# A change to a kernel

A Trainium2 kernel in raw Bass. Each change is traced through the code before it is run; then its result is given, and at the end why.

## The inputs

From the reference program:

~~~python
D_MODEL = 1024
BATCH = 1
SEQ = 256
DEPTH = 2
MIX = D_MODEL // 2
MOBA_HEAD_DIM = 64
MOBA_HEADS = MIX // MOBA_HEAD_DIM
MOBA_BLOCK = 256
MOBA_TOPK = 3
Q_BLOCK = 128
ROPE_THETA = 500000.0
ROPE_DIMS = MOBA_HEAD_DIM // 4
GLA_HEADS = 4
GLA_DK = MIX // 2
GLA_DV = MIX
GLA_GATE_RANK = 16
GLA_TAU = 16.0
GLA_CHUNK = 64
MLSTM_HEADS = 4
MLSTM_DQK = MIX
MLSTM_DV = MIX
MLSTM_CONV = 4
MLSTM_CHUNK = 64
N_BRANCHES = 3
D_FF = ((8 * D_MODEL // 3 + 255) // 256) * 256
N_EXPERTS = 8
TOP_K = 2
MOE_BLOCK = 256
EPS = 1e-6
IN_LAYOUT = (
    ('moba_q', MIX), ('moba_k', MIX), ('moba_v', MIX),
    ('gla_q', GLA_DK), ('gla_k', GLA_DK), ('gla_v', GLA_DV),
    ('gla_a', GLA_GATE_RANK), ('gla_r', GLA_DV),
    ('mlstm_q', MLSTM_DQK), ('mlstm_k', MLSTM_DQK), ('mlstm_v', MLSTM_DV),
    ('mlstm_i', MLSTM_HEADS), ('mlstm_f', MLSTM_HEADS), ('mlstm_o', MLSTM_DV),
    ('merge_gate', N_BRANCHES * D_MODEL),
)
N_IN = sum(size for _, size in IN_LAYOUT)
def setup_inputs(seed: int = 0) -> dict:
    key = jax.random.key(seed)
    ks = jax.random.split(key, 26)
    f32 = jnp.float32
    def nrm(k, shape, scale):
        return jax.random.normal(k, shape, f32) * scale
    n_dense = (DEPTH + 1) // 2
    n_moe = DEPTH // 2
    f_off = _col_offset('mlstm_f')
    b_in = nrm(ks[3], (DEPTH, N_IN), 0.02)
    b_in = b_in.at[:, f_off:f_off + MLSTM_HEADS].add(jnp.linspace(3.0, 6.0, MLSTM_HEADS))
    return {
        'x': nrm(ks[0], (BATCH, SEQ, D_MODEL), 1.0),
        'attn_norm_g': 1.0 + nrm(ks[1], (DEPTH, D_MODEL), 0.02),
        'w_in': nrm(ks[2], (DEPTH, D_MODEL, N_IN), D_MODEL ** -0.5),
        'b_in': b_in,
        'mlstm_conv_w': nrm(ks[4], (DEPTH, MLSTM_CONV, 2 * MLSTM_DQK), MLSTM_CONV ** -0.5),
        'mlstm_conv_b': nrm(ks[5], (DEPTH, 2 * MLSTM_DQK), 0.02),
        'gla_gate_w': nrm(ks[6], (DEPTH, GLA_GATE_RANK, GLA_DK), GLA_GATE_RANK ** -0.5),
        'gla_gate_b': nrm(ks[7], (DEPTH, GLA_DK), 0.02),
        'gla_norm_g': 1.0 + nrm(ks[8], (DEPTH, GLA_DV), 0.02),
        'w_up_moba': nrm(ks[9], (DEPTH, MIX, D_MODEL), MIX ** -0.5),
        'w_up_gla': nrm(ks[10], (DEPTH, MIX, D_MODEL), MIX ** -0.5),
        'w_up_mlstm': nrm(ks[11], (DEPTH, MIX, D_MODEL), MIX ** -0.5),
        'w_o': nrm(ks[12], (DEPTH, D_MODEL, D_MODEL), D_MODEL ** -0.5),
        'ffn_norm_g': 1.0 + nrm(ks[13], (DEPTH, D_MODEL), 0.02),
        'ffn_w_gate': nrm(ks[14], (n_dense, D_MODEL, D_FF), D_MODEL ** -0.5),
        'ffn_w_up': nrm(ks[15], (n_dense, D_MODEL, D_FF), D_MODEL ** -0.5),
        'ffn_w_down': nrm(ks[16], (n_dense, D_FF, D_MODEL), D_FF ** -0.5),
        'router_w': nrm(ks[17], (n_moe, D_MODEL, N_EXPERTS), D_MODEL ** -0.5),
        'router_b': nrm(ks[18], (n_moe, N_EXPERTS), 0.01),
        'moe_w_gate': nrm(ks[19], (n_moe, N_EXPERTS, D_MODEL, D_FF), D_MODEL ** -0.5),
        'moe_w_up': nrm(ks[20], (n_moe, N_EXPERTS, D_MODEL, D_FF), D_MODEL ** -0.5),
        'moe_w_down': nrm(ks[21], (n_moe, N_EXPERTS, D_FF, D_MODEL), D_FF ** -0.5),
        'final_norm_g': 1.0 + nrm(ks[22], (D_MODEL,), 0.02),
    }
def setup_inputs(seed=0):
    import zlib
    import numpy as np
    out = dict(_drawn_inputs(seed))
    spreads = {}
    factors = {'mlstm_conv_b': 8.0, 'gla_gate_b': 4.468, 'final_norm_g': 2.832}
    for name, (base, spread) in spreads.items():
        noise = np.random.default_rng([zlib.crc32(name.encode()), seed]).standard_normal(out[name].shape)
        drawn = base * np.exp(spread * noise) if base else spread * noise
        out[name] = jnp.asarray(drawn.astype(out[name].dtype))
    for name, factor in factors.items():
        out[name] = (out[name] * factor).astype(out[name].dtype)
    return out
~~~

## The kernel

This version passes the check below. Parts that the changes do not touch are left out, as marked.

~~~python
import numpy as np
def program(nc, x, w_in, b_in, cols_d, w_small_d, gate_w, w_up, w_o, ffn_gate, ffn_up, ffn_down,
            router_d, router_b, moe_gate, moe_up, moe_down, ffn_norm_g, final_g, rope_d, out):
    import concourse.bass as bass
    from concourse import mybir
    from contextlib import ExitStack
    f32, f32r, bf16 = mybir.dt.float32, mybir.dt.float32r, mybir.dt.bfloat16
    i8, i32, u32 = mybir.dt.int8, mybir.dt.int32, mybir.dt.uint32
    ACT, ALU, AX = mybir.ActivationFunctionType, mybir.AluOpType, mybir.AxisListType.X
    P = 128
    T, D = x.shape
    NT = T // P
    L = w_in.shape[0]
    MIX = D // 2
    KT = D // P
    F = ffn_gate.shape[1]
    E = moe_gate.shape[0]
# ... lines 18 to 24 left out
    W = 512
# ... lines 26 to 50 left out
    NF = F // 256
    FFC = 3 * NF
# ... lines 53 to 88 left out
    EXPERT, nexp = {}, [0] * 8
# ... lines 90 to 101 left out
    PRO, EPI = {6: 1, 7: 1}, {6: 2, 7: 2}
    PASS_FILL = [[nfill[b] for b in range(8)]]
# ... lines 104 to 125 left out
    for kind, i, c in FF:
# ... lines 127 to 135 left out
    with ctx:
        def sb(name, shape, dt=f32):
            return ctx.enter_context(nc.sbuf_tensor(name, shape, dt))
        def sem(name):
            return ctx.enter_context(nc.semaphore(name))
# ... lines 141 to 144 left out
        xt = sb("xt", [P, NT, D])
        xn = sb("xn", [P, NT, D])
# ... lines 147 to 150 left out
        ytok = sb("ytok", [P, NT, MIX])
        bias = sb("bias", [P, 3, W])
        tmp = sb("tmp", [P, 3072])
        ident = sb("ident", [P, P])
# ... lines 155 to 161 left out
        ones = sb("ones", [P, 2])
        gw = sb("gw", [16, T])
        st = sb("st", [P, 128])
# ... lines 165 to 202 left out
        lgT = tmp[0:E, 512:512 + T]
        ysb_hi, ysb_lo = hT_hi[:, :, P:2 * P], hT_lo[:, :, P:2 * P]
        selT = yT_hi[:, 0:NT, P:2 * P]
        fin_g = tmp[:, D:2 * D]
# ... lines 207 to 226 left out
        ss, var, y0, nt0 = (st[:, 2 * i:2 * i + 2] for i in range(4))
        ss1, var0 = st[:, 10:12], st[:, 12:14]
        rstds = st[:, 120:128].rearrange("p (q t) -> p q t", t=NT)
        rfin = st[:, 8:10]
        rb = ytok[:, 0, 0:T]
        rcol = ytok[:, 1, 0:T].rearrange("p (t n) -> p t n", t=NT)
# ... lines 233 to 240 left out
        ps = ctx.enter_context(nc.psum_tensor("ps", [P, 8, W], f32))
# ... lines 242 to 247 left out
        drained = [sem(f"bank_drained{i}") for i in range(8)]
# ... lines 249 to 253 left out
        fg_in = sem("norm_gains_in")
        consts = sem("masks_built")
        moe_consts = sem("moe_tables_built")
        pads = sem("conv_pads_zeroed")
# ... lines 258 to 266 stand in the diff
        ws_hi_ready = sem("small_hi_ready")
        ws_ready = sem("small_ready")
        rope_done = sem("rope_done")
        p_ready = sem("probs_ready")
# ... lines 271 to 298 left out
        zeroed = sem("expert_rows_zeroed")
# ... lines 300 to 313 left out
        def moe_fill(pas, e, tag, i):
            b, k = EXPERT[tag, i]
            return b, PASS_FILL[pas][b] + PRO.get(b, 0) + k + e * nexp[b]
        @block.sync
        def _(sp):
# ... lines 319 to 322 left out
            sp.dma_start(cols[:, :, :], cols_d.rearrange("l p n -> p l n")).then_inc(c_in, 16)
# ... lines 324 to 343 left out
            for l in range(L):
                for n in range(2 * NU):
                    g = LAYER_BASE[l] + n
                    if g >= RM:
                        sp.wait_ge(lo_ready, g - RM + 1)
# ... lines 349 to 351 left out
                    for h in range(2):
                        sp.dma_start(v[:, h * k // 2:(h + 1) * k // 2, :], s[:, h * k // 2:(h + 1) * k // 2, :])\
# ... lines 354 to 356 left out
                if l == 0:
                    for n, (kind, i, c) in enumerate(FF):
                        g = 2 * NU + n
                        sp.wait_ge(lo_ready, g - RM + 1)
                        load_ff(slot_raw(g, False), lambda r, q: ffn_gate[r, q], lambda r, q: ffn_up[r, q],
                                lambda r, q: ffn_down[r, q], kind, i, c, raw_in[g % RM])
            sp.wait_ge(lo_ready, MOE_BASE)
            sp.wait_ge(merged_ready, L * NT)
            def moe_loads(pas):
                with sp.Fori(0, E) as e:
                    for j, (kind, i, c) in enumerate(FF):
                        sp.wait_ge(lo_ready, e * FFC + (MOE_BASE + pas * E * FFC + j - RE + 1))
# ... lines 369 to 371 left out
                                moe_in[j % RE])
            moe_loads(0)
            sp.wait_ge(pos_ready, 1)
# ... lines 375 to 384 stand in the diff
            def fence(ins):
                nonlocal built
                ins.then_inc(consts, 1)
                built += 1
                pool.wait_ge(consts, built)
            fence(nc.gpsimd.memset(ident[:, :], 0.0))
            fence(nc.gpsimd.affine_select(out=ident[:, :], in_=ident[:, :], compare_op=ALU.not_equal, fill=1.0,
                                          base=0, pattern=[[-1, P]], channel_multiplier=1))
            pool.dma_start(ws_raw, w_small_d[0]).then_inc(ws_in, 16)
            pool.dma_start(gw[0:16, :], gate_w[0]).then_inc(ws_in, 16)
            pool.dma_start(bias[:, 0, :], b_in[0, OFF["mq"]:OFF["mq"] + W].partition_broadcast(P))\
                .then_inc(bias_in[0], 16)
            pool.dma_start(rope[:, :, :, :], rope_d).then_inc(c2_in, 16)
            nc.gpsimd.memset(ones[:, :], 1.0)
# ... lines 399 to 406 left out
            nc.gpsimd.affine_select(out=v, in_=v, compare_op=ALU.is_ge, fill=-1e30, base=0,
# ... lines 408 to 413 left out
            fence(nc.gpsimd.affine_select(out=sel4[:, :, :], in_=sel4[:, :, :], compare_op=ALU.not_equal, fill=1.0,
                                          base=0, pattern=[[1, 4], [0, P]], channel_multiplier=-1))
# ... lines 416 to 458 left out
            pool.wait_ge(y_ready, 2 * L * NT)
            pool.dma_start(ws_raw[:, 0:KT * E], router_d).then_inc(ws_in, 16)
            pool.dma_start(fin_g, final_g.partition_broadcast(P)).then_inc(fg_in, 16)
            pool.dma_start(ffn_g, ffn_norm_g[L - 1].partition_broadcast(P)).then_inc(fg_in, 16)
            pool.wait_ge(fg_in, 48)
        @block.tensor
        def _(pe):
# ... lines 466 to 476 left out
            def await_drained(l, tag, i=0):
                b, k = FILL[l, tag, i]
                pe.wait_ge(drained[b], k + 1)
# ... lines 480 to 625 left out
            pe.wait_ge(consts, 2)
            for h in range(2):
                norm_transposes(0, h)
            for l in range(L):
# ... lines 630 to 678 left out
                pe.wait_ge(consts, 4)
# ... lines 680 to 743 left out
                if l == 0:
                    def hidden_T(i):
                        for t in range(NT):
                            await_drained(0, f"gu{i}", t)
# ... lines 748 to 753 left out
                    for n, (kind, i, c) in enumerate(FF):
# ... lines 755 to 757 left out
                        elif i == 0:
                            for q in (2 * c, 2 * c + 1):
                                await_drained(0, "fnorm", q)
                        pe.wait_ge(lo_ready, g + 1)
                        s = g % RS
                        if kind == "gu":
                            for t in range(NT):
                                b = claim(0, f"gu{i}", t) if c == 0 else FILL[0, f"gu{i}", t][0]
                                for kk in range(4):
                                    k = 4 * c + kk
                                    for pa, (a, r) in enumerate(for_3):
                                        ins = mm(ps[:, b, :], hT[a][:, k, t * P:(t + 1) * P],
                                                 wsp[r][:, s, kk * W:(kk + 1) * W],
                                                 start=(k == 0 and pa == 0), stop=(k == KT - 1 and pa == 2))
                                if c:
                                    done(ins, 0, f"gu{i}", t)
                                if n == 0 and t == 0:
                                    ffn_transposes(0, 1)
                        else:
                            for h in range(2):
                                for t in range(NT):
                                    q = 2 * h + t
                                    b = claim(0, "acc", q) if i == 0 else FILL[0, "acc", q][0]
                                    for kk in range(2):
                                        for pa, (a, r) in enumerate(for_3):
                                            ins = mm(ps[:, b, :], yT[a][:, 2 * (i % 2) + kk, t * P:(t + 1) * P],
                                                     wsp[r][:, s, kk * D + h * W:kk * D + (h + 1) * W],
                                                     start=(i == 0 and kk == 0 and pa == 0),
                                                     stop=(i == NF - 1 and kk == 1 and pa == 2))
                                    if i == NF - 1:
                                        done(ins, 0, "acc", q)
                                    if i == NF - 1 and q == 2:
                                        norm_transposes(1, 0)
                        if USED[g][0] == "w":
# ... lines 792 to 802 stand in the diff
            done(ins, 1, "logits")
            await_drained(1, "logits")
            b = claim(1, "lgT")
            for t in range(NT):
                ins = nc.tensor.transpose(ps[:, b, t * E:(t + 1) * E], lgT[:, t * P:(t + 1) * P], ident[0:E, 0:E])
            done(ins, 1, "lgT")
# ... lines 809 to 816 left out
            def gather(banks, waits):
                for i in range(2):
                    pe.wait_ge(drained[banks[i]], waits[i])
                    for kk in range(4):
                        k = 4 * i + kk
                        for t in range(NT):
                            ins = mm(ps[:, banks[i], kk * P:(kk + 1) * P], xn[:, t, k * P:(k + 1) * P], sel[:, t, :],
# ... lines 824 to 830 left out
                        ins = mm(ps[:, b, :], selT[:, t, :], y[:, 4 * h:4 * h + 4, :], start=(y is ysb_hi),
                                 stop=(y is ysb_lo))
                    ins.then_inc(full[b], 1)
            def moe_pass(pas):
# ... lines 835 to 841 stand in the diff
                        pe.wait_ge(drained[b], k)
                        return b
                    def hidden_T(i):
                        b, k = moe_fill(pas, e, f"gu{i}", 0)
                        pe.wait_ge(drained[b], k + 1)
                        b = bank(f"hT{i}")
                        for m in range(2):
                            ins = nc.tensor.transpose(ps[:, b, m * P:(m + 1) * P], hid[:, i % 2, m * P:(m + 1) * P],
                                                      ident[:, :])
                        ins.then_inc(full[b], 1)
                    for n, (kind, i, c) in enumerate(FF):
                        if n < 2:
                            pe.wait_ge(drained[6 + n], base[6 + n] + PRO[6 + n] + e * nexp[6 + n])
                        if n == FFC - 1:
                            pe.wait_ge(sel_ready, pas * (E + 1) + 2 + e)
                            fb = [moe_fill(pas, e, "gather", q) for q in range(2)]
                            gather([f[0] for f in fb], [f[1] for f in fb])
                        if kind == "dn":
                            b, k = moe_fill(pas, e, f"hT{i}", 0)
                            pe.wait_ge(drained[b], k + 1)
                        pe.wait_ge(lo_ready, e * FFC + (MOE_BASE + pas * E * FFC + n + 1))
                        s = n % RS
                        if kind == "gu":
                            b = bank(f"gu{i}") if c == 0 else EXPERT[f"gu{i}", 0][0]
                            for kk in range(4):
                                k = 4 * c + kk
                                for pa, (a, r) in enumerate(for_3):
                                    ins = mm(ps[:, b, :], hT[a][:, k, 0:P], wsp[r][:, s, kk * W:(kk + 1) * W],
# ... lines 870 to 872 left out
                        else:
                            for h in range(2):
                                b = bank("acc", h) if i == 0 else EXPERT["acc", h][0]
                                for kk in range(2):
                                    for pa, (a, r) in enumerate(for_3):
                                        ins = mm(ps[:, b, :], yT[a][:, 2 * (i % 2) + kk, 0:P],
                                                 wsp[r][:, s, kk * D + h * W:kk * D + (h + 1) * W],
                                                 start=(i == 0 and kk == 0 and pa == 0),
                                                 stop=(i == NF - 1 and kk == 1 and pa == 2))
                                if i == NF - 1:
# ... lines 883 to 893 stand in the diff
                        if kind == "dn" and i == 4:
                            b = bank("selT")
                            for t in range(NT):
                                nc.tensor.transpose(ps[:, b, t * P:(t + 1) * P], sel[:, t, :], ident[:, :])
# ... lines 898 to 901 left out
                for q in (3, 4, 5):
                    pe.wait_ge(drained[q], base[q] + E * nexp[q])
                for t in range(NT):
                    scatter(t, lambda h: (6 + h, base[6 + h] + PRO[6] + E * nexp[6 + h] + t))
# ... lines 906 to 910 left out
        def _(act):
            copy, A = nc.scalar.copy, nc.scalar.activation
# ... lines 913 to 917 left out
            def await_full(l, tag, i=0):
                b, k = FILL[l, tag, i]
                act.wait_ge(full[b], k + 1)
                return b
            def await_drained(l, tag, i=0):
                b, k = FILL[l, tag, i]
                act.wait_ge(drained[b], k + 1)
# ... lines 925 to 932 left out
            def ahead(l, name, c=1):
                split_to(LAYER_BASE[l] + CPOS[name, c] + 2)
            def squares(h):
                for t in range(NT):
                    c = slice(h * W, (h + 1) * W)
                    A(xn[:, t, c], xt[:, t, c], ACT.Square, accum_out=(ss, ss1)[h][:, t:t + 1]).then_inc(stat, 1)
            def norm_stats():
                q = norms[0]
                norms[0] += 1
                act.wait_ge(statv, q + 1)
                A(nt0, var, ACT.Sqrt).then_inc(stat, 1)
            def hi_of(l, tag, i, dst, gain=None):
                b = await_full(l, tag, i)
# ... lines 946 to 949 left out
                for m in range(2):
                    k = 2 * i + m
                    ins = A(dst[:, k, :], ps[:, b, m * T:(m + 1) * T], ACT.Copy,
                            scale=cols[:, l, gain + k:gain + k + 1])
                ins.then_inc(hi_part, 1)
            def sigmoid_gates(l, name):
                b, h = int(name[1]), int(name.endswith("'"))
                for t in range(NT):
                    await_drained(l, name, t)
                    A(gates[:, h, t, :], gates[:, h, t, :], ACT.Sigmoid).then_inc(gate_ready, 1)
            def conv_head(l, name):
# ... lines 961 to 963 left out
                for m in range(4):
                    v = conv_in[:, u + m, 3:3 + T]
                    ins = A(v, v, ACT.Identity, bias=cols[:, l, C_BL + u + m:C_BL + u + m + 1])
                link(ins)
                for m in range(4):
                    c = C_CW + 4 * (u + m)
# ... lines 970 to 975 stand in the diff
                    hi_of(l, "norm", i, hT_hi, C_AG)
                split_to(LAYER_BASE[l])
                for i in range(2, 4):
                    hi_of(l, "norm", i, hT_hi, C_AG)
# ... lines 980 to 985 stand in the diff
                    await_full(l - 1, "acc", 3)
                copy(ws_hi[:, 0:KT * SW], ws_raw).then_inc(ws_hi_ready, 1)
                ahead(l, "mq")
                ahead(l, "mk")
                ahead(l, "mv")
                for i in range(2):
                    b = await_full(l, "qkT", i)
# ... lines 993 to 997 left out
                A(sc[:, 0, :, :], sc[:, 0, :, :], ACT.Exp, scale=HD ** -0.5).then_inc(p_ready, 1)
                ahead(l, "gr")
                act.wait_ge(sub_ready, 2 * l + 2)
                A(sc[:, 1, :, :], sc[:, 1, :, :], ACT.Exp, scale=HD ** -0.5).then_inc(p_ready, 1)
                ahead(l, "lq")
                conv_head(l, "lq")
                def probs_out(g):
                    for hh in (0, 2):
                        b = await_full(l, f"pT{g}", hh)
# ... lines 1007 to 1011 left out
                await_full(l, "pT0", 3)
# ... lines 1013 to 1019 left out
                A(cumf[0:4, :], cumf[0:4, :], ACT.Ln, bias=1.0).then_inc(lsg2, 1)
# ... lines 1021 to 1025 left out
                A(gE, gE, ACT.Exp, scale=1.0 / TAU).then_inc(gla_exp, 1)
                act.wait_ge(rows_ready, l + 1)
                A(fls[0:4, :], fls[0:4, :], ACT.Exp, scale=-1.0).then_inc(floors, 1)
# ... lines 1029 to 1031 left out
                A(gr, gr, ACT.Silu).then_inc(gate_ready, 1)
                for u in range(2):
                    act.wait_ge(conv3, 2 * l + u + 1)
                    A(mqk[:, 4 * u:4 * u + 4, :], mqk[:, 4 * u:4 * u + 4, :], ACT.Silu).then_inc(mqk_ready, 1)
                for i in range(2):
                    await_drained(l, "lo", i)
                A(lo, lo, ACT.Sigmoid).then_inc(gate_ready, 1)
# ... lines 1039 to 1045 left out
                for t in range(NT):
                    b = await_full(l, "go", t)
                    A(tmp[:, t * W:(t + 1) * W], ps[:, b, :], ACT.Square).then_inc(gstat, 1)
# ... lines 1049 to 1051 left out
                A(gy0, gn0, ACT.Exp, scale=-0.5).then_inc(gstat, 1)
                ahead(l, "up0")
                await_drained(l, "mb", 1)
                A(mE, mE, ACT.Exp, scale=-1.0).then_inc(mEr, 1)
# ... lines 1056 to 1077 left out
                if l == L - 1:
                    act.wait_ge(ws_in, 32 * L + 16)
# ... lines 1080 to 1093 left out
                if l == 0:
                    for n, (kind, i, c) in enumerate(FF):
                        if n != 1:
                            split_to(2 * NU + n + 2)
                        if kind == "gu" and c == 1:
                            act.wait_ge(rstd_ready, 2)
                            for t in range(NT):
                                b = await_full(0, f"gu{i}", t)
                                A(silu_g[:, t, :], ps[:, b, 0:256], ACT.Silu, scale=rstds[:, 1, t:t + 1])\
                                    .then_inc(silu_ready, 1)
                        if kind == "dn" and i + 1 < NF or (kind, i, c) == ("gu", 1, 0):
                            i = i + 1 if kind == "dn" else 0
                            b = await_full(0, f"hT{i}")
                            copy(yT_hi[:, 2 * (i % 2):2 * (i % 2) + 2, :],
                                 ps[:, b, :].rearrange("p (m n) -> p m n", m=2)).then_inc(hi_part, 1)
            def split_moe(pas, e, j):
                act.wait_ge(moe_in[j % RE], e * (32 * FFC // RE) + 32 * (pas * E * FFC // RE + j // RE + 1))
                if j < 2 and pas == 0:
                    act.wait_ge(*last_use(MOE_BASE + j - RS))
                elif j < 2:
                    act.wait_ge(*moe_last_use(pas - 1, E - 1, FFC + j - RS))
                elif j - RS < FFC:
                    act.wait_ge(*moe_last_use(pas, e, j - RS))
                copy(w_hi[:, j % RS, :], slot_raw(j, True)).then_inc(hi_ready, 1)
            act.wait_ge(router_d2, 1)
            A(g12[:, :, 0:1], g12[:, :, 0:1], ACT.Exp).then_inc(router_e, 1)
            for j in range(2):
                split_moe(0, 0, j)
# ... lines 1122 to 1125 left out
                        .then_inc(hi_part, 1)
            def moe_pass(pas):
                base = PASS_FILL[pas]
                if pas:
# ... lines 1130 to 1147 stand in the diff
                                b = moe_full("acc", h)
                                A(ysb_hi[:, 4 * h:4 * h + 4, :], ps[:, b, :].rearrange("p (m n) -> p m n", m=4),
                                  ACT.Copy, scale=gslot).then_inc(hi_part, 1)
                        if kind == "gu" and c == 1:
                            b = moe_full(f"gu{i}")
                            A(silu_g[:, i % 2, :], ps[:, b, 0:256], ACT.Silu).then_inc(silu_ready, 1)
                        if kind == "dn" and i + 1 < NF or (kind, i, c) == ("gu", 1, 0):
                            i = i + 1 if kind == "dn" else 0
# ... lines 1156 to 1174 stand in the diff
            tt, ts, stt = V.tensor_tensor, V.tensor_scalar, V.scalar_tensor_tensor
            seq, nsplit, nhi, nb, nnorm, nsilu = [0], [0], [0], [0], [0], [0]
            def note(ins):
                seq[0] += 1
# ... lines 1179 to 1184 left out
            def await_full(l, tag, i=0):
                b, k = FILL[l, tag, i]
                dve.wait_ge(full[b], k + 1)
                return b
            def await_drained(l, tag, i=0):
                b, k = FILL[l, tag, i]
                dve.wait_ge(drained[b], k + 1)
# ... lines 1192 to 1198 left out
            def ahead(l, name, c=1):
                split_to(LAYER_BASE[l] + CPOS[name, c] + 2)
            def rsqrt(y, v, t0, r):
                link(tt(t0, y, y, ALU.mult))
# ... lines 1203 to 1209 stand in the diff
                link(ts(var0, ss, 1.0 / D, EPS, ALU.mult, ALU.add))
                dve.wait_ge(stat, 5 * q + 4)
                stt(var, ss1, 1.0 / D, var0, ALU.mult, ALU.add).then_inc(statv, 1)
                dve.wait_ge(statv, q + 1)
                dve.wait_ge(stat, 5 * q + 5)
                link(V.reciprocal(y0, nt0))
# ... lines 1216 to 1223 stand in the diff
                dve.wait_ge(hi_part, nhi[0])
                if gain is None:
                    ins = tt(dst_lo[:, 2 * i:2 * i + 2, :], ps[:, b, :].rearrange("p (m n) -> p m n", m=2),
                             dst_hi[:, 2 * i:2 * i + 2, :], ALU.subtract)
                else:
                    for m in range(2):
                        k = 2 * i + m
                        ins = stt(dst_lo[:, k, :], ps[:, b, m * T:(m + 1) * T], cols[:, l, gain + k:gain + k + 1],
                                  dst_hi[:, k, :], ALU.mult, ALU.subtract)
                ins.then_inc(drained[b], 1)
            def biased(l, name, dst):
# ... lines 1235 to 1237 left out
                for t in range(NT):
                    b = await_full(l, name, t)
                    stt(dst(t), ps[:, b, :], rstds[:, 2 * l, t:t + 1], bias[:, s, :], ALU.mult, ALU.add)\
                        .then_inc(drained[b], 1)
            def merge(l, br, h):
                dve.wait_ge(gate_ready, NG * l + GATES[f"g{br}" + "'" * h])
                for t in range(NT):
                    b = await_full(l, f"up{br}", 2 * h + t)
                    dst = gates[:, h, t, :] if br else xn[:, t, h * W:(h + 1) * W]
# ... lines 1247 to 1257 left out
            def soft_scores(l, g):
                for hh in range(4):
                    b = await_full(l, f"s{g}", hh)
# ... lines 1261 to 1274 left out
            def probs_out(l, g):
                for hh in (1, 3):
                    b = await_full(l, f"pT{g}", hh)
                    V.tensor_copy(pT[:, hh, :], ps[:, b, 0:384]).then_inc(drained[b], 1)
            def moba_rows(l, g):
                settle()
                for t in range(NT):
                    b = await_full(l, f"pv{g}", t)
# ... lines 1283 to 1285 left out
            def conv_rows(l, name):
                u = 4 * (name == "lk")
                dve.wait_ge(pads, 2 * l + 1)
                for i in range(2):
                    b = await_full(l, name, i)
                    tt(conv_in[:, u + 2 * i:u + 2 * i + 2, 3:3 + T], ps[:, b, :].rearrange("p (m n) -> p m n", m=2),
                       rb.unsqueeze(1).to_broadcast([P, 2, T]), ALU.mult).then_inc(drained[b], 1)
            def conv_taps(l, u):
                dve.wait_ge(conv0, 2 * l + u + 1)
                for i in range(1, 4):
                    for m in range(4 * u, 4 * u + 4):
                        c = C_CW + 4 * m + i
                        ins = stt(mqk[:, m, :], conv_in[:, m, i:i + T], cols[:, l, c:c + 1], mqk[:, m, :],
# ... lines 1299 to 1310 left out
            for l in range(L):
                for i in range(2):
                    lo_of(l, "norm", i, hT_hi, hT_lo, C_AG)
                split_to(LAYER_BASE[l])
                if l:
                    for t in range(NT):
                        b = await_full(0, "acc", 2 + t)
                        tt(xt[:, t, W:D], xt[:, t, W:D], ps[:, b, :], ALU.add).then_inc(drained[b], 1)
# ... lines 1319 to 1324 stand in the diff
                ins.then_inc(rb_ready, 1)
                small_parts(l + 1, KT * SW)
                ahead(l, "mq")
                biased(l, "mq", lambda t: zqk[:, t, 0:MIX])
                b = await_full(l, "rb")
                V.tensor_copy(rb, ps[:, b, 0:T]).then_inc(drained[b], 1)
                ahead(l, "mk")
                biased(l, "mk", lambda t: zqk[:, t, MIX:2 * MIX])
                if l == 0:
                    dve.wait_ge(c2_in, 16)
                    dve.wait_ge(consts, 4)
                for t in range(NT):
                    await_drained(l, "mk", t)
                    await_drained(l, "mq", t)
# ... lines 1339 to 1347 left out
                b = await_full(l, "small")
# ... lines 1349 to 1360 left out
                for i in (2, 3):
                    b = await_full(l, "qkT", i)
# ... lines 1363 to 1365 left out
                for i in range(2):
                    b = await_full(l, "gqk", i)
# ... lines 1368 to 1383 left out
                b = await_full(l, "ga")
# ... lines 1385 to 1405 left out
                link(V.tensor_tensor_scan(fls[0:4, :], ones_row[0:4, :], cumf[0:4, :], 0.0, ALU.mult, ALU.add))
                link(tt(gl[0:4, :], iT[0:4, :], fls[0:4, :], ALU.subtract))
                link(V.tensor_tensor_scan(rmax[0:4, :], gl[0:4, :], gl[0:4, :], 0.0, ALU.max, ALU.max))
# ... lines 1409 to 1421 left out
                for m in range(2):
                    e1, e2 = a3[:, m, 2 * CH - 1:2 * CH], a3[:, m, 3 * CH - 1:3 * CH]
                    note(ts(gx[:, m, 0:CH], qd[:, m, 2 * CH:3 * CH], e1, None, ALU.mult))
                    note(ts(gx[:, m, 2 * CH:3 * CH], qd[:, m, 3 * CH:4 * CH], e2, None, ALU.mult))
                settle()
                for m in range(2):
                    ins = ts(gx[:, m, CH:2 * CH], gx[:, m, 2 * CH:3 * CH], a3[:, m, 2 * CH - 1:2 * CH], None, ALU.mult)
                    if m:
# ... lines 1430 to 1438 stand in the diff
                    b = await_full(l, "gs", h)
                    V.copy_predicated(g_att[:, h, :], gmask[:, :], ps[:, b, 0:384]).then_inc(drained[b], 1)
                ahead(l, "g0'", 0)
                for i in range(2):
                    lo_of(l, "yT0", i, yT_hi, yT_lo)
                ahead(l, "g0'")
                biased(l, "g0'", lambda t: gates[:, 1, t, :])
                dve.wait_ge(gstat, 3 * l + 2)
                link(V.reduce_sum(gss, tmp[:, 0:2 * W].rearrange("p (h n) -> p h n", h=8), AX))
                ts(gvar, gss, 1.0 / 128, EPS, ALU.mult, ALU.add).then_inc(gstatv, 1)
# ... lines 1449 to 1451 left out
                for t in range(NT):
                    b = await_full(l, "go", t)
                    tt(ytok[:, t, :].rearrange("p (h n) -> p h n", h=4), ps[:, b, :].rearrange("p (h n) -> p h n", h=4),
# ... lines 1455 to 1458 left out
                for i in range(2):
                    b = await_full(l, "mb", i)
                    for hh in range(2):
                        h = 2 * i + hh
                        ts(mE[:, h, 0:T], ps[:, b, hh * T:(hh + 1) * T], lcol[:, h:h + 1], 0.0, ALU.subtract, ALU.max)
                        ins = ts(mE[:, h, T:T + P], ps[:, b, hh * T + P:(hh + 1) * T], lcol[:, 4 + h:5 + h], 0.0,
# ... lines 1465 to 1467 left out
                for t in range(NT):
                    await_drained(l, "go", t)
                    tt(ytok[:, t, :], ytok[:, t, :], gr[:, t, :], ALU.mult).then_inc(y_ready, 1)
# ... lines 1471 to 1481 left out
                for h in range(4):
                    b = await_full(l, "ms", h)
# ... lines 1484 to 1492 left out
                b = await_full(l, "mo", 2)
# ... lines 1494 to 1497 left out
                for t in range(NT):
                    b = await_full(l, "mo", t)
# ... lines 1500 to 1502 left out
                for t in range(NT):
                    await_drained(l, "mo", t)
                    tt(ytok[:, t, :], ytok[:, t, :], lo[:, t, :], ALU.mult).then_inc(y_ready, 1)
# ... lines 1506 to 1524 left out
                for h, name in enumerate(("wo", "wo'")):
                    for t in range(NT):
                        b = await_full(l, name, t)
# ... lines 1528 to 1531 left out
                    for i in range(2 * h, 2 * h + 2):
                        lo_of(l, "fnorm", i, hT_hi, hT_lo, C_FG)
                norm(rstds[:, 2 * l + 1, :])
                if l == 0:
                    for n, (kind, i, c) in enumerate(FF):
                        if n != 1:
                            split_to(2 * NU + n + 2)
                        if kind == "gu" and c == 1:
                            for t in range(NT):
                                b = await_full(0, f"gu{i}", t)
                                nsilu[0] += 1
                                dve.wait_ge(silu_ready, nsilu[0])
                                stt(hid[:, t, :], ps[:, b, 256:512], rstds[:, 1, t:t + 1], silu_g[:, t, :],
                                    ALU.mult, ALU.mult).then_inc(drained[b], 1)
                        if kind == "dn" and i + 1 < NF or (kind, i, c) == ("gu", 1, 0):
                            i = i + 1 if kind == "dn" else 0
                            b = await_full(0, f"hT{i}")
                            nhi[0] += 1
                            dve.wait_ge(hi_part, nhi[0])
                            r = slice(2 * (i % 2), 2 * (i % 2) + 2)
                            tt(yT_lo[:, r, :], ps[:, b, :].rearrange("p (m n) -> p m n", m=2), yT_hi[:, r, :],
                               ALU.subtract).then_inc(drained[b], 1)
                    for t in range(NT):
                        b = await_full(0, "acc", t)
                        tt(xt[:, t, 0:W], xt[:, t, 0:W], ps[:, b, :], ALU.add).then_inc(drained[b], 1)
            def split_moe(pas, e, j):
                dve.wait_ge(hi_ready, e * FFC + (MOE_BASE + pas * E * FFC + j + 1))
                tt(w_lo[:, j % RS, :], slot_raw(j, True), w_hi[:, j % RS, :], ALU.subtract).then_inc(lo_ready, 1)
# ... lines 1560 to 1571 stand in the diff
            ins.then_inc(drained[b], 1)
            await_drained(1, "lgT")
            for t in range(NT):
                note(V.max(m8[:, t, :], lg[:, t, :]))
            settle()
            tt(g12[:, :, 0:1], m8[:, :, 1:2], m8[:, :, 0:1], ALU.subtract).then_inc(router_d2, 1)
            for t in range(NT):
                note(V.max_index(idx[:, t, :], m8[:, t, :], lg[:, t, :]))
            settle()
            link(V.tensor_copy(idf, idx))
            for t in range(NT):
                for a in range(2):
                    note(ts(oh[:, a, t, :], iota[:, 0:E], idf[:, t, a:a + 1], None, ALU.is_equal))
# ... lines 1585 to 1587 left out
            b = await_full(1, "rank")
            dve.wait_ge(ind_ready, 1)
            note(stt(pos[:, :, 0:E], ps[:, b, 0:NT * E].rearrange("p (t n) -> p t n", t=NT), 1.0, ind, ALU.add, ALU.mult))
            V.reduce_max(g12[:, 1, 3:4], ps[:, b, 2 * E:3 * E], AX).then_inc(drained[b], 1)
            await_drained(1, "rank")
            settle()
            note(ts(pos[:, :, E:2 * E], pos[:, :, 0:E], -1.0 - P, None, ALU.add))
            link(ts(pos[:, :, 0:E], pos[:, :, 0:E], -1.0, None, ALU.add))
            V.tensor_copy(cnt_i[:, :], g12[:, 1, 3:4]).then_inc(pos_ready, 1)
# ... lines 1597 to 1621 left out
            HIX = NF + 4
            def moe_pass(pas):
                base = PASS_FILL[pas]
                hb = HI0 + pas * (2 + E * HIX)
                select(slice(pas * E, pas * E + 1))
                for j in range(2):
                    split_moe(pas, 0, j)
                gather_lo((6, 7), (base[6] + 1, base[7] + 1), hb)
                if pas == 0:
                    gates_of_picks()
                V.tensor_copy(gcur.unsqueeze(2), gmat[:, :, pas * E:pas * E + 1])
                for v in (selT, ysb_hi, ysb_lo):
                    ins = V.tensor_copy(v, zeros.unsqueeze(1).to_broadcast([P, v.shape[1], P]))
                ins.then_inc(zeroed, 1)
                def add_rows(t, fill):
                    for h in range(2):
                        b, k = fill(h)
                        dve.wait_ge(full[b], k + 1)
                        dve.wait_ge(drained[b], k)
                        r = xt[:, t, h * W:(h + 1) * W]
                        tt(r, r, ps[:, b, :], ALU.add).then_inc(drained[b], 1)
                def expert(e, last):
                    nh = 0
                    def moe_full(tag, i=0):
                        b, k = moe_fill(pas, e, tag, i)
# ... lines 1647 to 1659 stand in the diff
                                nh += 1
                                stt(ysb_lo[:, 4 * h:4 * h + 4, :], ps[:, b, :].rearrange("p (m n) -> p m n", m=4),
                                    gslot, ysb_hi[:, 4 * h:4 * h + 4, :], ALU.mult, ALU.subtract)\
                                    .then_inc(drained[b], 1)
                        if kind == "gu" and c == 1:
                            b = moe_full(f"gu{i}")
                            dve.wait_ge(silu_ready, e * NF + (NT * NF + pas * E * NF + i + 1))
                            tt(hid[:, i % 2, :], silu_g[:, i % 2, :], ps[:, b, 256:512], ALU.mult)\
# ... lines 1668 to 1675 stand in the diff
                            b = moe_full(f"hT{ih}")
                            dve.wait_ge(hi_part, e * HIX + (hb + 2 + nh + 1))
                            nh += 1
# ... lines 1679 to 1684 stand in the diff
                            V.tensor_copy(selT, ps[:, b, 0:T].rearrange("p (t n) -> p t n", t=NT))\
                                .then_inc(drained[b], 1)
                            V.tensor_copy(gcur.unsqueeze(2), gmat[:, :, bass.ds(e + (pas * E + 1), 1)])
                            select(bass.ds(e + (pas * E + 1), 1))
                    assert nh == HIX
                with dve.Fori(0, E - 1) as e:
                    expert(e, False)
                expert(E - 1, True)
                for t in range(NT):
                    add_rows(t, lambda h: (6 + h, base[6 + h] + PRO[6] + E * nexp[6 + h] + t))
                for q in (6, 7):
                    dve.wait_ge(drained[q], base[q] + PRO[q] + E * nexp[q] + EPI[q])
            moe_pass(0)
# ... lines 1698 to 1706 stand in the diff
    from concourse.bass_utils import run_bass_kernel_spmd
    L, D, _ = inputs["w_in"].shape
    T, P, KT = inputs["x"].shape[1], 128, D // 128
    a = {k: np.ascontiguousarray(v) for k, v in inputs.items()}
    def column(v, tiles):
        return v.reshape(L, tiles, P).transpose(0, 2, 1)
    b = a["b_in"]
    conv_w = a["mlstm_conv_w"].transpose(0, 2, 1).reshape(L, 8, P, 4).transpose(0, 2, 1, 3).reshape(L, P, 32)
    w_small = np.zeros((L, P, KT, 80), np.float32)
    b_small = np.zeros((L, P, 3), np.float32)
    for i, (at, src, n) in enumerate(((0, 4624, 4), (32, 4628, 4), (64, 2560, 16))):
        w_small[:, :, :, at:at + n] = a["w_in"][:, :, src:src + n].reshape(L, KT, P, n).transpose(0, 2, 1, 3)
        b_small[:, 0:n, i] = b[:, src:src + n]
    w_small = w_small.reshape(L, P, KT * 80)
# ... lines 1721 to 1745 left out
~~~

## The check

Each version is built for the chip and then run in the instruction-level simulator with its race detector on. The run must end, and the outputs must be finite and agree with the reference within bounds. A version can fail by a data race, a semaphore race, a deadlock, NaN or inf, wrong values, a read of memory that it has not written, or a refusal by the build. The simulator fills memory that was never written with NaN and refuses most reads of bytes that still belong to an earlier tile.

## Change 1, to the kernel above

~~~diff
--- before.py
+++ after.py
@@ -258,9 +258,11 @@
         act_seq = sem("act_seq")
         dve_seq = sem("dve_seq")
         out_done = sem("out_done")
+        final_rows = sem("final_rows")
+        rfin_ready = sem("final_rstd")
+        scaled = [sem(f"final_tile{i}_scaled") for i in range(NT)]
         stat = sem("row_stats_ready")
         statv = sem("row_stats_scaled")
-        xn_ready = sem("xn_ready")
         rstd_ready = sem("rstd_ready")
         rb_ready = sem("rstd_columns_ready")
         hi_part = sem("hi_part_ready")
@@ -375,10 +377,12 @@
             many = sp.value_load(cnt_i[0:1, 0:1], min_val=0, max_val=T)
             with sp.If(many > P):
                 moe_loads(1)
-            for t in range(NT):
-                sp.wait_ge(xn_ready, t + 1)
-                sp.dma_start(out[t * P:(t + 1) * P, :], xn[:, t, :]).then_inc(out_done, 16)
-            sp.wait_ge(out_done, 16 * NT)
+            for h in range(2):
+                for t in range(NT):
+                    sp.wait_ge(scaled[t], h + 1)
+                    sp.dma_start(out[t * P:(t + 1) * P, h * W:(h + 1) * W], xn[:, t, h * W:(h + 1) * W])\
+                        .then_inc(out_done, 16)
+            sp.wait_ge(out_done, 32 * NT)
         @block.gpsimd
         def _(pool):
             built = 0
@@ -792,11 +796,11 @@
                             ins.then_inc(w_used, 1)
                         if kind == "dn" and i + 1 < NF or (kind, i, c) == ("gu", 1, 0):
                             hidden_T(i + 1 if kind == "dn" else 0)
-            for i in range(4):
-                await_drained(L - 1, "fnorm", i)
             pe.wait_ge(ws_ready, L + 1)
             b = claim(1, "logits")
             for k in range(KT):
+                if k % 2 == 0:
+                    await_drained(L - 1, "fnorm", k // 2)
                 for pa, (a, r) in enumerate(for_3):
                     ins = mm(ps[0:E, b, 0:T], ws[a][:, k * E:(k + 1) * E], hT[r][:, k, :],
                              start=(k == 0 and pa == 0), stop=(k == KT - 1 and pa == 2))
@@ -835,7 +839,6 @@
                 base = PASS_FILL[pas]
                 pe.wait_ge(sel_ready, pas * (E + 1) + 1)
                 gather((6, 7), (base[6], base[7]))
-                pe.wait_ge(zeroed, pas + 1)
                 with pe.Fori(0, E) as e:
                     def bank(tag, i=0):
                         b, k = moe_fill(pas, e, tag, i)
@@ -883,11 +886,12 @@
                                     ins.then_inc(full[b], 1)
                         if EUSED[n][0] == "w":
                             ins.then_inc(w_used, 1)
-                        if kind == "gu" and c == 1 and i == 0:
+                        if (kind, i, c) == ("gu", 1, 0):
+                            pe.wait_ge(zeroed, pas + 1)
                             for q in (3, 4, 5):
                                 pe.wait_ge(drained[q], base[q] + e * nexp[q])
                             scatter(0, lambda h: moe_fill(pas, e, "sc0", h))
-                        if (kind, i, c) == ("gu", 1, 0):
+                        if (kind, i, c) == ("gu", 2, 0):
                             scatter(1, lambda h: moe_fill(pas, e, "sc1", h))
                         if kind == "dn" and i + 1 < NF or (kind, i, c) == ("gu", 1, 0):
                             hidden_T(i + 1 if kind == "dn" else 0)
@@ -970,6 +974,8 @@
                     ins = A(mqk[:, u + m, :], conv_in[:, u + m, 0:T], ACT.Identity, scale=cols[:, l, c:c + 1],
                             bias=cols[:, l, C_CB + u + m:C_CB + u + m + 1])
                 ins.then_inc(conv0, 1)
+            act.wait_ge(consts, 2)
+            A(y0, ident[:, 0:2], ACT.Copy)
             act.wait_ge(c_in, 16)
             for l in range(L):
                 for i in range(2):
@@ -980,6 +986,7 @@
                 split_to(LAYER_BASE[l] + 1)
                 squares(0)
                 squares(1)
+                ahead(l, "mq", 0)
                 norm_stats()
                 act.wait_ge(ws_in, 32 * (l + 1))
                 if l:
@@ -1130,18 +1137,19 @@
                     for j in range(2):
                         split_moe(pas, 0, j)
                 gather_hi((6, 7), (base[6] + 1, base[7] + 1))
-                def expert(e, last):
+                def expert(e, first, end, last):
                     def moe_full(tag, i=0):
                         b, k = moe_fill(pas, e, tag, i)
                         act.wait_ge(full[b], k + 1)
                         return b
                     for n, (kind, i, c) in enumerate(FF):
+                        if not first <= n < end:
+                            continue
+                        if n + 2 < FFC or not last:
+                            split_moe(pas, e, n + 2)
                         if n == FFC - 1:
                             fb = [moe_fill(pas, e, "gather", q) for q in range(2)]
                             gather_hi([f[0] for f in fb], [f[1] + 1 for f in fb])
-                        if n + 2 < FFC or not last:
-                            split_moe(pas, e, n + 2)
-                        if n == FFC - 1:
                             b, k = moe_fill(pas, e, "selT", 0)
                             act.wait_ge(drained[b], k + 1)
                             for h in range(2):
@@ -1156,19 +1164,28 @@
                             b = moe_full(f"hT{i}")
                             copy(yT_hi[:, 2 * (i % 2):2 * (i % 2) + 2, 0:P],
                                  ps[:, b, 0:2 * P].rearrange("p (m n) -> p m n", m=2)).then_inc(hi_part, 1)
+                seam = 3 * (NF // 2)
+                expert(0, 0, seam, False)
                 with act.Fori(0, E - 1) as e:
-                    A(nt0, y0, ACT.Silu)
-                    expert(e, False)
-                expert(E - 1, True)
-                for q in (6, 7):
-                    act.wait_ge(drained[q], base[q] + PRO[q] + E * nexp[q] + EPI[q])
+                    expert(e, seam, FFC, False)
+                    expert(e + 1, 0, seam, False)
+                expert(E - 1, seam, FFC, True)
             moe_pass(0)
             many = act.value_load(cnt_i[0:1, 0:1], min_val=0, max_val=T)
             with act.If(many > P):
                 moe_pass(1)
+            A(nt0, ones[:, 0:2], ACT.Sqrt)
+            for t in range(NT):
+                for h in range(2):
+                    act.wait_ge(final_rows, 2 * t + h + 1)
+                    scratch = ytok[:, h, :] if t == 0 else tmp[:, h * W:(h + 1) * W]
+                    A(scratch, xt[:, t, h * W:(h + 1) * W], ACT.Square, accum_out=(ss, ss1)[h][:, t:t + 1])\
+                        .then_inc(stat, 1)
+            norm_stats()
+            act.wait_ge(rfin_ready, 1)
             for h in range(2):
-                squares(h)
-            norm_stats()
+                c = slice(h * W, (h + 1) * W)
+                A(xn[:, 1, c], xn[:, 1, c], ACT.Copy, scale=rfin[:, 1:2]).then_inc(scaled[1], 1)
         @block.vector
         def _(dve):
             V = nc.vector
@@ -1203,7 +1220,7 @@
                 link(tt(t0, t0, v, ALU.mult))
                 link(ts(t0, t0, -0.5, 1.5, ALU.mult, ALU.add))
                 link(tt(r, y, t0, ALU.mult))
-            def norm(r):
+            def norm(r, ready=None):
                 q = nnorm[0]
                 nnorm[0] += 1
                 dve.wait_ge(stat, 5 * q + 2)
@@ -1216,8 +1233,8 @@
                 link(tt(nt0, y0, y0, ALU.mult))
                 link(tt(nt0, nt0, var, ALU.mult))
                 link(ts(nt0, nt0, -0.5, 1.5, ALU.mult, ALU.add))
-                tt(r, y0, nt0, ALU.mult).then_inc(rstd_ready, 1)
-                dve.wait_ge(rstd_ready, q + 1)
+                tt(r, y0, nt0, ALU.mult).then_inc(ready or rstd_ready, 1)
+                dve.wait_ge(ready or rstd_ready, 1 if ready else q + 1)
             def lo_of(l, tag, i, dst_hi, dst_lo, gain=None):
                 b = await_full(l, tag, i)
                 nhi[0] += 1
@@ -1319,6 +1336,7 @@
                 for i in range(2, 4):
                     lo_of(l, "norm", i, hT_hi, hT_lo, C_AG)
                 split_to(LAYER_BASE[l] + 1)
+                ahead(l, "mq", 0)
                 norm(rstds[:, 2 * l, :])
                 for t in range(NT):
                     ins = V.tensor_copy(rcol[:, t, :], rstds[:, 2 * l, t:t + 1].to_broadcast([P, P]))
@@ -1430,9 +1448,10 @@
                         ins.then_inc(gla_ops, 1)
                     else:
                         note(ins)
-                ahead(l, "g0")
+                ahead(l, "g0", 0)
                 b = await_full(l, "lc")
                 V.tensor_copy(lcol, ps[:, b, 0:16]).then_inc(drained[b], 1)
+                ahead(l, "g0")
                 biased(l, "g0", lambda t: gates[:, 0, t, :])
                 dve.wait_ge(pads, 2 * l + 2)
                 for h in range(4):
@@ -1560,12 +1579,12 @@
             dve.wait_ge(moe_consts, 2)
             dve.wait_ge(fg_in, 48)
             note(V.tensor_copy(iota, iota_i))
-            b = await_full(1, "logits")
-            V.tensor_copy(lgT, ps[0:E, b, 0:T]).then_inc(drained[b], 1)
             r = rstds[:, 2 * L - 1, :]
             def rows(t):
                 note(stt(xn[:, t, :], xt[:, t, :], r[:, t:t + 1], ffn_g, ALU.mult, ALU.mult))
             rows(0)
+            b = await_full(1, "logits")
+            V.tensor_copy(lgT, ps[0:E, b, 0:T]).then_inc(drained[b], 1)
             b = await_full(1, "lgT")
             for t in range(NT):
                 ins = stt(lg[:, t, :], ps[:, b, t * E:(t + 1) * E], r[:, t:t + 1], rbias, ALU.mult, ALU.add)
@@ -1647,13 +1666,12 @@
                         dve.wait_ge(full[b], k + 1)
                         return b
                     for n, (kind, i, c) in enumerate(FF):
+                        if n != 1 and (n + 2 < FFC or not last):
+                            split_moe(pas, e, n + 2)
                         if n == FFC - 1:
                             fb = [moe_fill(pas, e, "gather", q) for q in range(2)]
                             gather_lo([f[0] for f in fb], [f[1] + 1 for f in fb], e * HIX + (hb + 2 + nh))
                             nh += 2
-                        if n != 1 and (n + 2 < FFC or not last):
-                            split_moe(pas, e, n + 2)
-                        if n == FFC - 1:
                             for h in range(2):
                                 b = moe_full("acc", h)
                                 dve.wait_ge(hi_part, e * HIX + (hb + 2 + nh + 1))
@@ -1668,8 +1686,7 @@
                                 .then_inc(drained[b], 1)
                             if i == 0:
                                 split_moe(pas, e, n + 2)
-                                add_rows(0, lambda h: moe_fill(pas, e, "sc0", h))
-                        if kind == "gu" and c == 0 and i == 1:
+                        if (kind, i, c) == ("gu", 2, 0):
                             add_rows(1, lambda h: moe_fill(pas, e, "sc1", h))
                         if kind == "dn" and i + 1 < NF or (kind, i, c) == ("gu", 1, 0):
                             ih = i + 1 if kind == "dn" else 0
@@ -1679,6 +1696,8 @@
                             r = slice(2 * (ih % 2), 2 * (ih % 2) + 2)
                             tt(yT_lo[:, r, 0:P], ps[:, b, 0:2 * P].rearrange("p (m n) -> p m n", m=2),
                                yT_hi[:, r, 0:P], ALU.subtract).then_inc(drained[b], 1)
+                            if kind == "gu":
+                                add_rows(0, lambda h: moe_fill(pas, e, "sc0", h))
                         if kind == "dn" and i == 4:
                             b = moe_full("selT")
                             V.tensor_copy(gslot, ps[:, b, T:T + 1])
@@ -1698,9 +1717,14 @@
             many = dve.value_load(cnt_i[0:1, 0:1], min_val=0, max_val=T)
             with dve.If(many > P):
                 moe_pass(1)
-            norm(rfin)
             for t in range(NT):
-                stt(xn[:, t, :], xt[:, t, :], rfin[:, t:t + 1], fin_g, ALU.mult, ALU.mult).then_inc(xn_ready, 1)
+                for h in range(2):
+                    c = slice(h * W, (h + 1) * W)
+                    tt(xn[:, t, c], xt[:, t, c], fin_g[:, c], ALU.mult).then_inc(final_rows, 1)
+            norm(rfin, rfin_ready)
+            for h in range(2):
+                c = slice(h * W, (h + 1) * W)
+                ts(xn[:, 0, c], xn[:, 0, c], rfin[:, 0:1], None, ALU.mult).then_inc(scaled[0], 1)
 def kernel(**inputs):
     import concourse.bacc as bacc
     from concourse import mybir
~~~

### Trace

1. The hunks, in order.
 - Semaphores: `xn_ready` goes; `final_rows`, `rfin_ready` and `scaled[0..1]` come.
 - SP: four half-row output DMAs behind `scaled[t]`, final wait `32 * NT`.
 - PE: `fnorm` waits move inside the logits loop; the `zeroed` wait moves to the first scatter; scatter 0 moves to `(gu,1,0)`, scatter 1 to `(gu,2,0)`.
 - ACT: a Copy of `ident` into `y0`; `ahead(l, "mq", 0)`; the expert loop is rotated at `seam`; split before gather; new final squares and a scaling of `xn[:, 1]`.
 - DVE: `norm` takes `ready`; matching `ahead` calls; `lc` drained earlier; `rows(0)` before logits; `add_rows` moved; a new final block.

2. SP. `scaled[0]` gets two increments from DVE (h=0, 1) and `scaled[1]` two from ACT. The waits are h=0: both at 1; h=1: both at 2. Each half DMA reads only the columns whose increment it awaits. Four DMAs of 16 give 64, and `32 * NT` with NT=2 is 64. The counts agree.

3. Logits on PE. k=0,2,4,6 wait for `fnorm` 0..3, and each `lo_of` covers columns 2i and 2i+1 of `hT`. Tile k=1 is covered by fill 0, and k=7 by fill 3. The bank claim now precedes those waits; its previous-fill wait lies in an omitted helper. DVE runs `lo_of` for all four before it waits for `logits`, so no cycle appears in the printed lines.

4. ACT warm-up. `act.wait_ge(consts, 2)` comes after the memset and the `affine_select` of `ident`, both fenced. ident is [P, P] and y0 is [P, 2], so the shape `[:, 0:2]` matches. Does DVE's `V.reciprocal(y0, nt0)` collide with it? DVE waits for `stat` 5q+5, set by ACT's later Sqrt; the Trainium skill gives ScalarE a strict FIFO queue, so this Copy is behind that increment. Closed.

5. Early splits. `ahead(l, "mq", 0)` is placed on both ACT and DVE before the norm's remaining part. ACT's precedes `norm_stats`, DVE's precedes `norm`. ACT has already issued its squares by then, and neither split depends on `statv`. On DVE, `ahead(l, "g0", 0)` comes before `lc` and the rest after it. The omitted position table sets the counts, but `split_to` takes targets in increasing order in both places.

6. The expert chunks. D_FF is 2816, so NF=11, FFC=33 and seam=15. ACT runs expert 0 over n=0..14; then for e=0..6 it runs e over 15..32 and e+1 over 0..14; then expert 7 over 15..32. With E=8 each expert sees every n exactly once, in the old order. In the first half n+2 is at most 16, so `last=False` changes nothing; the last expert skips n=31 and n=32. Closed.

7. Split before gather at n=32, both engines. j=34 needs the use of chunk 34-RS. Taking RS to be at least 3, as the existing two-ahead splitting suggests, the chunk is at most 31, which PE finishes before the gather at n=32. PE does not need that gather's drains to reach that use. No cycle follows.

8. Scatters. The printed branches give the order gu0c0, gu0c1, gu1c0, gu1c1, dn0, gu2c0. PE at n=2: matmuls, `zeroed`, scatter 0, `hidden_T(0)`. DVE at n=2: split, hT0 low part, `add_rows(0)`. The hT0 transpose waits for gu0's drain, made at n=1. At n=5 both engines do scatter 1 and `add_rows(1)`, and DVE drained scatter 0 at n=2. Whether the order of fills per bank still holds rests on the `EXPERT` table in omitted lines; the epilogue's `(6 + h, ...)` suggests banks 6 and 7, but this does not settle it. `selT` is rewritten only at dn4 and `ysb` only at n=32, after both scatters. Before n=2, PE reads only columns 0:P of `hT` and `yT`, not the zeroed columns, so the moved `zeroed` wait still covers the first reader.

9. Final block, buffers. For t=1 the scratch is `tmp[:, 0:1024]` and `fin_g` is `tmp[:, 1024:2048]`, so these are disjoint. For t=0 the scratch is `ytok`. ACT waits for `final_rows` before each square, and DVE, strict FIFO, has finished its earlier work by then. `ones` supplies a finite Sqrt input.

10. Final block, `stat`. Four norms came before (two per layer), so q=4 and the base is 20. DVE's `norm` starts with `dve.wait_ge(stat, 5 * q + 2)`, that is 22, then runs `ts(var0, ss, 1.0 / D, EPS, ...)`, reading both columns of `ss`. Which ACT instructions make 21 and 22? In `squares(h)` the loop is over t for one h: `squares(0)` writes ss[0], ss[1], giving 2, and `squares(1)` writes ss1[0], ss1[1], giving 4. The threshold suits that order.

11. The new code has `for t` outside and `for h` inside, with `(ss, ss1)[h][:, t:t + 1]`. Run by hand: t=0,h=0 writes ss[0], stat 21; t=0,h=1 writes ss1[0], stat 22; t=1,h=0 writes ss[1], stat 23; t=1,h=1 writes ss1[1], stat 24. At 22 column 1 of `ss` has not necessarily been written.

12. Does something else order the third square before DVE's read? `final_rows` runs from DVE to ACT only: the third square waits for value 3, and DVE goes on to its fourth multiply and then `norm` without hearing back. The next `stat` wait, 24, stands after the read of `ss`. `statv` and `rfin_ready` come later still. ACT may be writing ss[:, 1] while DVE reads it, or may not have begun. If late, DVE takes an old sum from the previous norm, and row tile 1 gets a wrong rstd. The read and write are unordered on every schedule, whatever their timing.

13. Remainder: `ts(xn[:, 0, c], ..., rfin[:, 0:1])` follows the `rfin_ready` self-wait. ACT's `xn[:, 1]` scaling follows `final_rows` 4 and `rfin_ready` 1. `rfin_ready` is incremented once. These hold.

14. Weighing. The bank order in step 8 depends on unprinted lines and shows no fault in the printed ones. The unordered accumulator write of `ss[:, 1:2]` against DVE's read after `stat` 22 follows from printed lines and lacks an edge on all schedules. Wrong values are a possible consequence of it, but the race detector should meet the missing order first. The forecast is a data race in the final norm.

Verdict before the run: it fails with a data race (chance of passing: 4 in 100).

### Result

The version failed with a data race.

~~~text
RaceCondition: Single-core race (core 0)
READ(st) without proper synchronization with prior op WRITE(st) which is Activation instruction #819, but this READ is only synchronized with Activation instructions through #818.
Prior Instruction I-8603 : ACT Activation wait:S[final_rows]>=3 out=[dt.float32@tmp_set:[[3072, 128], [1, 512]], dt.float32@st_set+1:[[128, 128], [1, 1]]] in=[dt.float32@xt_set+1024:[[2048, 128], [1, 512]], 0, 1, 0] func=ActivationFunctionType.Square  update:S[row_stats_ready]++1
Current Instruction I-11103 : DVE TensorScalarPtr wait:S[row_stats_ready]>=22 out=[dt.float32@st_set+12:[[128, 128], [1, 2]]] in=[dt.float32@st_set:[[128, 128], [1, 2]], 0.0009765625, 0.000001] op0=AluOpType.mult reverse0=False op1=AluOpType.add reverse1=False apply_transpose=False is_tensor_scalar_addr=False is_scalar_tensor_tensor=False is_tensor_tensor_scan=False negate_second_output=False  update:S[dve_seq]++1
~~~

## Trying a fix

Steps 10 to 12 found this. Activation #819 (I-8603, `final_rows` 3) writes `st_set+1`, `ss[:, 1:2]`; I-11103 reads both `ss` columns after 22, which reaches only #818. Completing `ss` by 22 repairs it: swapping ACT's two new `for` lines suffices and leaves the shared `norm` alone.

~~~diff
--- before.py
+++ after.py
@@ -1176,6 +1176,6 @@
                 moe_pass(1)
             A(nt0, ones[:, 0:2], ACT.Sqrt)
-            for t in range(NT):
-                for h in range(2):
+            for h in range(2):
+                for t in range(NT):
                     act.wait_ge(final_rows, 2 * t + h + 1)
                     scratch = ytok[:, h, :] if t == 0 else tmp[:, h * W:(h + 1) * W]
~~~

Increments 21 and 22 now complete both columns of `ss`, and 23 and 24 complete `ss1`, as `norm` expects. The waits on `final_rows` become 1, 3, 2, 4; each still covers its own half row, and DVE never waits for ACT while making those four, so no cycle arises. The scratch slices stay disjoint. What remains is a fault that the early stop hid, such as wrong values from the moved scatters, whose bank table is not printed; that seems unlikely. Chance of passing: 89 in 100.

The patched version passed the check.

The run confirms that swapping ACT's two loops closes the race and that nothing else stopped this version in the simulator; the patched version was not run on a chip. The patch cures the fault. The final block's other changes stay.

## Why change 1 failed

The rule comes from the code and the message: of ACT's own work, a wait for a count on `stat` covers only what ACT had completed when it made that count, and a later wait does not protect an earlier read. Before the change, `squares(h)`, with its inner loop over t, protected these lines: both columns of `ss` were written by the second increment. The Trainium skill calls unsynchronised access by independent engines a real hazard. A chip could take the previous norm's sum for tile 1, depending on timing; this was not run.

The trace in hindsight. The forecast was right. Step 11 decided it, with increments that recount correctly, and step 12 showed that no later edge protects the read. Step 7 took RS to be at least 3 and step 5 relied on an unprinted position table. Step 8 left the fill order to the unprinted `EXPERT` table. The patched version passed and leaves those places as the change made them, so in the simulator those doubts are settled. The trace named no second fault, and the run showed none.

To carry over. When a change reorders instructions that increment a shared counter, list which bytes each count covers, and compare every intermediate threshold in the unchanged consumer with what it reads next.
